# Retention score matmuls: one moving operand over the high and low query parts for the late key block, and the matching score evacuation on the vector engine

A Trainium2 kernel in raw Bass, reviewed for correctness before it was run.

## The reference

~~~python
import math
import jax
import jax.numpy as jnp
from jax import lax
import numpy as np
import jax, jax.numpy as jnp
D_MODEL = 2048
BATCH = 1
SEQ = 256
DEPTH = 1
D_MIX = D_MODEL
D_POOL = D_MIX // 2
POOL_WINDOWS = (2, 4, 8, 16)
N_POOL_GROUPS = len(POOL_WINDOWS)
POOL_GROUP = D_POOL // N_POOL_GROUPS
D_ATTN = D_MIX - D_POOL
HEAD_DIM = 128
N_HEADS = D_ATTN // HEAD_DIM
IDX_HEADS = 16
IDX_DIM = 64
TOPK_MAX = 256
Q_BLOCK = 128
D_FF = 5632
CONV_WIDTH = 3
EPS = 1e-6
D_IN = D_POOL + 3 * D_ATTN + IDX_HEADS * IDX_DIM + IDX_DIM + IDX_HEADS
def rmsnorm(x, g):
    xf = x.astype(jnp.float32)
    y = xf * lax.rsqrt(jnp.mean(xf * xf, axis=-1, keepdims=True) + EPS)
    return (y * g.astype(jnp.float32)).astype(x.dtype)
def pool_mixer(u, pool_w, pool_scale):
    B, S, C = u.shape
    uf = u.astype(jnp.float32)
    csum = jnp.concatenate([jnp.zeros((B, 1, C), jnp.float32), jnp.cumsum(uf, axis=1)], axis=1)
    t = jnp.arange(S)
    outs = []
    for gi, w in enumerate(POOL_WINDOWS):
        lo = jnp.maximum(t + 1 - w, 0)
        cnt = (t + 1 - lo).astype(jnp.float32)[None, :, None]
        c_g = csum[:, :, gi * POOL_GROUP:(gi + 1) * POOL_GROUP]
        mean = (c_g[:, 1:] - c_g[:, lo]) / cnt
        outs.append(mean - uf[:, :, gi * POOL_GROUP:(gi + 1) * POOL_GROUP])
    d = jnp.stack(outs, axis=2).astype(u.dtype)
    y = jnp.einsum('bsgc,gcd->bsgd', d, pool_w).reshape(B, S, C)
    return y * pool_scale
def dsa_attention(q, k, v, q_idx, k_idx, w_idx):
    B, S, H, Dh = q.shape
    topk = min(TOPK_MAX, S // 4)
    n_blocks = S // Q_BLOCK
    key_pos = jnp.arange(S)
    scale = Dh ** -0.5
    neg = jnp.finfo(jnp.float32).min
    def one_block(blk):
        start = blk * Q_BLOCK
        qb = lax.dynamic_slice_in_dim(q, start, Q_BLOCK, axis=1)
        qib = lax.dynamic_slice_in_dim(q_idx, start, Q_BLOCK, axis=1)
        wb = lax.dynamic_slice_in_dim(w_idx, start, Q_BLOCK, axis=1)
        q_pos = start + jnp.arange(Q_BLOCK)
        rel = jax.nn.relu(jnp.einsum('bthd,bsd->bths', qib.astype(jnp.float32), k_idx.astype(jnp.float32)))
        iscore = jnp.einsum('bths,bth->bts', rel, wb.astype(jnp.float32))
        causal = key_pos[None, :] <= q_pos[:, None]
        iscore = jnp.where(causal[None], iscore, neg)
        _, sel = lax.top_k(iscore, topk)
        valid = sel <= q_pos[None, :, None]
        k_sel = jax.vmap(lambda kb, ib: kb[ib])(k, sel)
        v_sel = jax.vmap(lambda vb, ib: vb[ib])(v, sel)
        s = jnp.einsum('bthd,btjhd->bhtj', qb, k_sel).astype(jnp.float32) * scale
        s = jnp.where(valid[:, None], s, neg)
        p = jax.nn.softmax(s, axis=-1).astype(v.dtype)
        return jnp.einsum('bhtj,btjhd->bthd', p, v_sel)
    out = lax.map(one_block, jnp.arange(n_blocks, dtype=jnp.int32))
    return jnp.transpose(out, (1, 0, 2, 3, 4)).reshape(B, S, H * Dh)
def conv_ffn(h, w_up, conv_w, conv_b, w_down):
    B, S, _ = h.shape
    up = h @ w_up
    up_p = jnp.pad(up, ((0, 0), (CONV_WIDTH - 1, 0), (0, 0)))
    c = conv_b + sum(conv_w[j] * up_p[:, j:j + S] for j in range(CONV_WIDTH))
    gate, val = jnp.split(c, 2, axis=-1)
    return (jax.nn.silu(gate) * val) @ w_down
def first_inputs(seed: int = 0) -> dict:
    key = jax.random.key(seed)
    ks = jax.random.split(key, 14)
    f32 = jnp.float32
    nrm = lambda k, shape, s: jax.random.normal(k, shape, f32) * s
    return {
        "x": nrm(ks[0], (BATCH, SEQ, D_MODEL), 1.0),
        "attn_norm_g": 1.0 + nrm(ks[1], (D_MODEL,), 0.02),
        "w_in": nrm(ks[2], (D_MODEL, D_IN), D_MODEL ** -0.5),
        "pool_w": nrm(ks[3], (N_POOL_GROUPS, POOL_GROUP, POOL_GROUP), POOL_GROUP ** -0.5),
        "pool_scale": 1.0 + nrm(ks[4], (D_POOL,), 0.02),
        "q_norm_g": 1.0 + nrm(ks[5], (HEAD_DIM,), 0.02),
        "k_norm_g": 1.0 + nrm(ks[6], (HEAD_DIM,), 0.02),
        "w_out": nrm(ks[7], (D_MIX, D_MODEL), D_MIX ** -0.5),
        "ffn_norm_g": 1.0 + nrm(ks[8], (D_MODEL,), 0.02),
        "w_up": nrm(ks[9], (D_MODEL, 2 * D_FF), D_MODEL ** -0.5),
        "conv_w": nrm(ks[10], (CONV_WIDTH, 2 * D_FF), CONV_WIDTH ** -0.5),
        "conv_b": nrm(ks[11], (2 * D_FF,), 0.01),
        "w_down": nrm(ks[12], (D_FF, D_MODEL), D_FF ** -0.5),
    }
def first_block(x, attn_norm_g, w_in, pool_w, pool_scale, q_norm_g, k_norm_g, w_out,
              ffn_norm_g, w_up, conv_w, conv_b, w_down):
    B, S, _ = x.shape
    for _layer in range(DEPTH):
        h = rmsnorm(x, attn_norm_g)
        z = h @ w_in
        o = 0
        u_pool = z[..., o:o + D_POOL]; o += D_POOL
        q = z[..., o:o + D_ATTN].reshape(B, S, N_HEADS, HEAD_DIM); o += D_ATTN
        k = z[..., o:o + D_ATTN].reshape(B, S, N_HEADS, HEAD_DIM); o += D_ATTN
        v = z[..., o:o + D_ATTN].reshape(B, S, N_HEADS, HEAD_DIM); o += D_ATTN
        q_idx = z[..., o:o + IDX_HEADS * IDX_DIM].reshape(B, S, IDX_HEADS, IDX_DIM); o += IDX_HEADS * IDX_DIM
        k_idx = z[..., o:o + IDX_DIM]; o += IDX_DIM
        w_idx = z[..., o:o + IDX_HEADS] * (IDX_HEADS ** -0.5) * (IDX_DIM ** -0.5)
        q = rmsnorm(q, q_norm_g)
        k = rmsnorm(k, k_norm_g)
        y_pool = pool_mixer(u_pool, pool_w, pool_scale)
        y_attn = dsa_attention(q, k, v, q_idx, k_idx, w_idx)
        x = x + jnp.concatenate([y_pool, y_attn], axis=-1) @ w_out
        x = x + conv_ffn(rmsnorm(x, ffn_norm_g), w_up, conv_w, conv_b, w_down)
    return x
DEPTH_2 = 2
N_MIXERS = 2
N_FOX_LAYERS = (DEPTH_2 + 1) // 2
N_RET_LAYERS = DEPTH_2 // 2
FOX_HEAD_DIM = 128
FOX_HEADS = D_MODEL // FOX_HEAD_DIM
FOX_WIDTH = FOX_HEADS * FOX_HEAD_DIM
FOX_BLOCK = 128
FOX_IN_COLS = 4 * FOX_WIDTH + FOX_HEADS
RET_QK_DIM = 256
RET_HEADS = D_MODEL // RET_QK_DIM
RET_V_DIM = 2 * RET_QK_DIM
RET_QK_WIDTH = RET_HEADS * RET_QK_DIM
RET_V_WIDTH = RET_HEADS * RET_V_DIM
RET_CHUNK = 128
RET_IN_COLS = 2 * RET_QK_WIDTH + 2 * RET_V_WIDTH
ROPE_BASE = 10000.0
LN_EPS = 1e-5
GN_EPS = 1e-6
QK_EPS = 1e-6
DEEPNORM_ALPHA = (2.0 * DEPTH_2) ** 0.25
DEEPNORM_BETA = (8.0 * DEPTH_2) ** -0.25
def layer_norm(x, g, b):
    xf = x.astype(jnp.float32)
    mu = jnp.mean(xf, axis=-1, keepdims=True)
    var = jnp.mean(jnp.square(xf - mu), axis=-1, keepdims=True)
    y = (xf - mu) * lax.rsqrt(var + LN_EPS) * g.astype(jnp.float32) + b.astype(jnp.float32)
    return y.astype(x.dtype)
def rms_norm(x, g):
    xf = x.astype(jnp.float32)
    y = xf * lax.rsqrt(jnp.mean(jnp.square(xf), axis=-1, keepdims=True) + QK_EPS) * g.astype(jnp.float32)
    return y.astype(x.dtype)
def group_norm_heads(x):
    mu = jnp.mean(x, axis=-1, keepdims=True)
    var = jnp.mean(jnp.square(x - mu), axis=-1, keepdims=True)
    return (x - mu) * lax.rsqrt(var + GN_EPS)
def rotary(t):
    S, d = t.shape[1], t.shape[-1]
    inv_freq = ROPE_BASE ** (-jnp.arange(0, d, 2, dtype=jnp.float32) / d)
    ang = jnp.arange(S, dtype=jnp.float32)[:, None] * inv_freq[None, :]
    cos = jnp.cos(ang)[None, :, None, :]
    sin = jnp.sin(ang)[None, :, None, :]
    t1, t2 = t[..., : d // 2], t[..., d // 2:]
    return jnp.concatenate([t1 * cos - t2 * sin, t1 * sin + t2 * cos], axis=-1)
def fox_branch(x, w_in, b_f, q_gain, k_gain, w_out):
    B, S, _ = x.shape
    proj = jnp.einsum('bsd,de->bse', x, w_in)
    q, k, v, gate, f_logit = jnp.split(
        proj, [FOX_WIDTH, 2 * FOX_WIDTH, 3 * FOX_WIDTH, 4 * FOX_WIDTH], axis=-1)
    def heads(t):
        return t.reshape(B, S, FOX_HEADS, FOX_HEAD_DIM).transpose(0, 2, 1, 3)
    q = rms_norm(heads(q), q_gain)
    k = rms_norm(heads(k), k_gain)
    v = heads(v)
    log_f = jax.nn.log_sigmoid((f_logit + b_f).astype(jnp.float32))
    c = jnp.cumsum(log_f, axis=1).transpose(0, 2, 1)
    n_blocks = S // FOX_BLOCK
    q_blocks = q.reshape(B, FOX_HEADS, n_blocks, FOX_BLOCK, FOX_HEAD_DIM).transpose(2, 0, 1, 3, 4)
    c_blocks = c.reshape(B, FOX_HEADS, n_blocks, FOX_BLOCK).transpose(2, 0, 1, 3)
    key_pos = jnp.arange(S)
    scale = FOX_HEAD_DIM ** -0.5
    def attend_block(args):
        qb, cb, blk = args
        s = jnp.einsum('bhqd,bhkd->bhqk', qb, k).astype(jnp.float32) * scale
        s = s + cb[..., :, None] - c[..., None, :]
        q_pos = blk * FOX_BLOCK + jnp.arange(FOX_BLOCK)
        s = jnp.where(key_pos[None, :] <= q_pos[:, None], s, -jnp.inf)
        p = jax.nn.softmax(s, axis=-1).astype(v.dtype)
        return jnp.einsum('bhqk,bhkd->bhqd', p, v)
    o = lax.map(attend_block, (q_blocks, c_blocks, jnp.arange(n_blocks)))
    o = o.transpose(1, 0, 3, 2, 4).reshape(B, S, FOX_WIDTH)
    y = o * jax.nn.silu(gate)
    return jnp.einsum('bse,ed->bsd', y, w_out)
def retention_branch(x, w_in, w_out):
    B, S, _ = x.shape
    proj = jnp.einsum('bsd,de->bse', x, w_in)
    q, k, v, gate = jnp.split(
        proj, [RET_QK_WIDTH, 2 * RET_QK_WIDTH, 2 * RET_QK_WIDTH + RET_V_WIDTH], axis=-1)
    q = rotary(q.reshape(B, S, RET_HEADS, RET_QK_DIM).astype(jnp.float32))
    k = rotary(k.reshape(B, S, RET_HEADS, RET_QK_DIM).astype(jnp.float32)) * (RET_QK_DIM ** -0.5)
    v = v.reshape(B, S, RET_HEADS, RET_V_DIM).astype(jnp.float32)
    log_gamma = jnp.log1p(-jnp.exp2(-5.0 - jnp.arange(RET_HEADS, dtype=jnp.float32)))
    pos = jnp.arange(RET_CHUNK, dtype=jnp.float32)
    diff = pos[:, None] - pos[None, :]
    intra_decay = jnp.where(diff >= 0,
                            jnp.exp(jnp.maximum(diff, 0.0)[None] * log_gamma[:, None, None]),
                            0.0)
    query_decay = jnp.exp((pos[None, :] + 1.0) * log_gamma[:, None])
    key_decay = jnp.exp((RET_CHUNK - 1.0 - pos[None, :]) * log_gamma[:, None])
    chunk_decay = jnp.exp(RET_CHUNK * log_gamma)
    n_chunks = S // RET_CHUNK
    def chunks(t):
        return t.reshape(B, n_chunks, RET_CHUNK, RET_HEADS, t.shape[-1]).transpose(1, 0, 3, 2, 4)
    def step(R, inp):
        qc, kc, vc = inp
        inner = jnp.einsum('bhqd,bhkd->bhqk', qc, kc) * intra_decay[None]
        o = (jnp.einsum('bhqk,bhkv->bhqv', inner, vc)
             + jnp.einsum('bhqd,bhdv->bhqv', qc, R) * query_decay[None, :, :, None])
        R = (R * chunk_decay[None, :, None, None]
             + jnp.einsum('bhkd,bhkv->bhdv', kc * key_decay[None, :, :, None], vc))
        return R, o
    R0 = jnp.zeros((B, RET_HEADS, RET_QK_DIM, RET_V_DIM), jnp.float32)
    _, o = lax.scan(step, R0, (chunks(q), chunks(k), chunks(v)))
    o = o.transpose(1, 0, 3, 2, 4)
    o = group_norm_heads(o).reshape(B, S, RET_V_WIDTH).astype(gate.dtype)
    y = o * jax.nn.silu(gate)
    return jnp.einsum('bse,ed->bsd', y, w_out)
def second_inputs(seed: int = 0) -> dict:
    key = jax.random.key(seed)
    ks = jax.random.split(key, 10)
    std_in = D_MODEL ** -0.5
    fox_col_scale = jnp.ones((FOX_IN_COLS,), jnp.float32).at[2 * FOX_WIDTH:3 * FOX_WIDTH].set(DEEPNORM_BETA)
    ret_col_scale = jnp.ones((RET_IN_COLS,), jnp.float32).at[
        2 * RET_QK_WIDTH:2 * RET_QK_WIDTH + RET_V_WIDTH].set(DEEPNORM_BETA)
    x = jax.random.normal(ks[0], (BATCH, SEQ, D_MODEL), jnp.float32)
    fox_w_in = jax.random.normal(ks[1], (N_FOX_LAYERS, D_MODEL, FOX_IN_COLS), jnp.float32) * std_in * fox_col_scale
    fox_b_f = 3.0 + 0.5 * jax.random.normal(ks[2], (N_FOX_LAYERS, FOX_HEADS), jnp.float32)
    fox_q_gain = 1.0 + 0.02 * jax.random.normal(ks[3], (N_FOX_LAYERS, FOX_HEAD_DIM), jnp.float32)
    fox_k_gain = 1.0 + 0.02 * jax.random.normal(ks[4], (N_FOX_LAYERS, FOX_HEAD_DIM), jnp.float32)
    fox_w_out = (jax.random.normal(ks[5], (N_FOX_LAYERS, FOX_WIDTH, D_MODEL), jnp.float32)
                 * (FOX_WIDTH ** -0.5) * DEEPNORM_BETA)
    ret_w_in = jax.random.normal(ks[6], (N_RET_LAYERS, D_MODEL, RET_IN_COLS), jnp.float32) * std_in * ret_col_scale
    ret_w_out = (jax.random.normal(ks[7], (N_RET_LAYERS, RET_V_WIDTH, D_MODEL), jnp.float32)
                 * (RET_V_WIDTH ** -0.5) * DEEPNORM_BETA)
    ln_gain = 1.0 + 0.02 * jax.random.normal(ks[8], (DEPTH_2, D_MODEL), jnp.float32)
    ln_bias = 0.02 * jax.random.normal(ks[9], (DEPTH_2, D_MODEL), jnp.float32)
    return {"x": x, "fox_w_in": fox_w_in, "fox_b_f": fox_b_f, "fox_q_gain": fox_q_gain,
            "fox_k_gain": fox_k_gain, "fox_w_out": fox_w_out, "ret_w_in": ret_w_in,
            "ret_w_out": ret_w_out, "ln_gain": ln_gain, "ln_bias": ln_bias}
def second_block(x, fox_w_in, fox_b_f, fox_q_gain, fox_k_gain, fox_w_out, ret_w_in, ret_w_out,
              ln_gain, ln_bias):
    h = x
    for i in range(DEPTH_2):
        j = i // N_MIXERS
        if i % N_MIXERS == 0:
            y = fox_branch(h, fox_w_in[j], fox_b_f[j], fox_q_gain[j], fox_k_gain[j], fox_w_out[j])
        else:
            y = retention_branch(h, ret_w_in[j], ret_w_out[j])
        h = layer_norm(DEEPNORM_ALPHA * h + y, ln_gain[i], ln_bias[i])
    return h
def setup_inputs(seed=0):
    out = dict(first_inputs(seed))
    for name, value in second_inputs(seed + 1).items():
        if name != "x":
            out[name + "_2"] = value
    return out
def reference(
    x, attn_norm_g, w_in, pool_w, pool_scale, q_norm_g, k_norm_g, w_out, ffn_norm_g, w_up,
    conv_w, conv_b, w_down, fox_w_in_2, fox_b_f_2, fox_q_gain_2, fox_k_gain_2, fox_w_out_2,
    ret_w_in_2, ret_w_out_2, ln_gain_2, ln_bias_2,
):
    x = first_block(
        x, attn_norm_g, w_in, pool_w, pool_scale, q_norm_g, k_norm_g, w_out, ffn_norm_g, w_up,
        conv_w, conv_b, w_down,
    )
    return second_block(
        x, fox_w_in_2, fox_b_f_2, fox_q_gain_2, fox_k_gain_2, fox_w_out_2, ret_w_in_2,
        ret_w_out_2, ln_gain_2, ln_bias_2,
    )
_drawn_inputs = setup_inputs
def setup_inputs(seed=0):
    import zlib
    import numpy as np
    out = dict(_drawn_inputs(seed))
    spreads = {}
    factors = {'pool_scale': 4.675,
     'q_norm_g': 8.0,
     'k_norm_g': 8.0,
     'ffn_norm_g': 4.061,
     'conv_b': 8.0,
     'fox_b_f_2': 3.858,
     'fox_q_gain_2': 8.0,
     'fox_k_gain_2': 8.0}
    for name, (base, spread) in spreads.items():
        noise = np.random.default_rng([zlib.crc32(name.encode()), seed]).standard_normal(out[name].shape)
        drawn = base * np.exp(spread * noise) if base else spread * noise
        out[name] = jnp.asarray(drawn.astype(out[name].dtype))
    for name, factor in factors.items():
        out[name] = (out[name] * factor).astype(out[name].dtype)
    return out
~~~

## The kernel before

This version passed the check below.

Parts that the change does not touch are left out, as marked.

~~~python
import numpy as np
import concourse.bass as bass
from concourse import mybir
from contextlib import ExitStack
F32 = mybir.dt.float32
F32R = mybir.dt.float32r
ALU = mybir.AluOpType
ACT = mybir.ActivationFunctionType
AX = mybir.AxisListType.X
P = 128
S = 256
TOK = S // P
D = 2048
KT = D // P
COL = 512
KC = 2
CH = KT // KC
NOUT = D // COL
HD = 128
EPS = 1e-6
LN_EPS = 1e-5
GN_EPS = 1e-6
NEG = -1e30
TAKEN = -3e38
D_POOL = 1024
POOL_W = (2, 4, 8, 16)
POOL_HEAD = 16
IDX_HEADS, IDX_DIM = 16, 64
TOPK = 64
ATT_HEADS = 8
D_IN = 5200
C_Q, C_K, C_V, C_QI, C_KI = 1024, 2048, 3072, 4096, 5120
NARROW = IDX_DIM + IDX_HEADS
NARROW_K = 8
FORGET_PAD = 64
FORGET_LO = 32
WARM_START, WARM_NORM = 10, 16
LONG_FIRST = 4
HELD = 8
D_FF = 5632
PAIRS = D_FF // COL
FOX_HEADS = 16
GROUP = 4
FOX_GROUPS = FOX_HEADS // GROUP
RET_HEADS, RET_QK, RET_V = 8, 256, 512
RET_PAIR = 2
RET_GROUPS = RET_HEADS // RET_PAIR
ALPHA = (2.0 * 2) ** 0.25
RAW = 4
SPLIT = 4
LEAD = SPLIT - 1
STRIDE, TAIL_STRIDE = 5, 2
TAIL = 3 * TAIL_STRIDE + 6
HALF_AT = 8
RET_STRIDE, RET_TAIL_STRIDE = 10, 8
V_LO_AT = 25
TURN_AT, RET_TURN_AT = 26, 29
QK_HI_AT, QK_LO_AT = 37, 38
TURN_PER_SLOT = 4
HEAD_LATE = {1: 3, 2: 1, 3: 1}
GATE_AT = 1
Y_MOVE_AT, Y_PART_AT = 8, 14
QUAD = 32
OUT_PARTS = ((0, 0, D // 2), (0, D // 2, D // 2), (1, 0, D // 2), (1, D // 2, COL), (1, 3 * COL, COL))
L1_CHUNKS = 16 + 2 + 16 + 24 + 16 + 24 + 8 + 8
L1_BLOCKS = 2 + 1 + 2 + 3 + 8 + 3 + 4 + 8
FFN_IN, FFN_OUT = 2 * CH, NOUT * 2
FOX_IN, FOX_OUT = 4 * CH, NOUT * 2
RET_IN, RET_OUT = 6 * CH, NOUT * 4
# ... lines 70 to 72 left out
TOTAL = RET_0 + RET_GROUPS * (RET_IN + RET_OUT)
FFN_B = L1_BLOCKS
FOX_B = FFN_B + PAIRS * 6 + 4
FOX_PER = 8
RET_B = FOX_B + 1 + FOX_GROUPS * FOX_PER + 5
INDEX_AT = {5 + k: (2 * k, 2 * k + 1) for k in range(IDX_HEADS // 2)}
POOL_AT = 14
FIRST_HALF = L1_BLOCKS % 2
# ... lines 81 to 94 left out
def constants():
# ... lines 96 to 110 left out
    return {
# ... lines 112 to 114 left out
        "rotary": np.ascontiguousarray(rot.reshape(P, -1), dtype=np.float32),
        "decay": np.ascontiguousarray(dec.reshape(P, -1), dtype=np.float32),
    }
def mixers_kernel(nc, x, x_cols, w_in_narrow, fox_w_forget, w_in, pool_w, w_out, w_up, w_down, fox_w_in, fox_b_f, fox_w_out,
# ... lines 119 to 121 left out
    with ctx:
        def sb(name, shape, dt=F32):
            return ctx.enter_context(nc.sbuf_tensor(name, shape, dt))
        def sem(name):
            return ctx.enter_context(nc.semaphore(name))
# ... lines 127 to 136 left out
        squares_out = z[:, 0:4, :, :].rearrange("p b t c -> p (b t c)").rearrange("p (t d) -> p t d", t=TOK)
        qk_at = nc.sbuf_base
        qk = sb("qk", [P, TOK, 8, HD])
        tmp = sb("tmp", [P, 4 * COL])
        qT = sb("qT", [P, 2, S])
        kT = sb("kT", [P, 2, S])
        s_sb = sb("s_sb", [P, 3 * P])
        heads = sb("heads", [P, 2 * COL])
        y_sb = heads[:].rearrange("p (t c) -> p t c", t=TOK)
# ... lines 146 to 170 left out
        stats = sb("stats", [P, TOK, 4, 6])
        mv = sb("mv", [P, TOK, 2])
        row_sums = sb("row_sums", [P, TOK, NOUT])
        row_stat = sb("row_stat", [P, TOK, 4])
        ln_sums, ln_squares = sb("ln_sums", [P, TOK, NOUT]), sb("ln_squares", [P, TOK, NOUT])
        ln_stat = sb("ln_stat", [P, 4, TOK])
        spare = z[:, 4:6, :, :].rearrange("p b t c -> p (b t c)")
        pool_in = z[:, 2:6, :, :].rearrange("p b t c -> p (b t c)")[:, 0:8 * (S + 2)].rearrange("p (f s) -> p f s", f=8)
        sum_odd = tmp[:, 0:4 * (S + 8)].rearrange("p (f s) -> p f s", f=4)
        sum_even = qk[:].rearrange("p t h c -> p (t h c)")[:, 0:4 * (S + 4)].rearrange("p (f s) -> p f s", f=4)
        gate_cols = z[:, 3, :, :].rearrange("p t c -> p (t c)").rearrange("p (f s) -> p f s", f=GROUP)
        kwT, wT, diag, rbc = (spare[:, (2 + k) * S:(3 + k) * S] for k in range(4))
        fT = spare[0:FOX_HEADS, 0:5 * S].rearrange("p (a s) -> p a s", a=5)
        table = sb("table", [P, RET_HEADS * 3 * P])
        rel = table[:, 12 * P:18 * P].rearrange("p (b c) -> p b c", b=2)
        isc = table[:, 18 * P:21 * P]
        kiT = table[:, 21 * P:23 * P]
        arena_at = nc.sbuf_base
        arena = sb("arena", [P, 6144 + KT])
        def part(at, *shape):
            n = int(np.prod(shape))
            names = "abc"[:len(shape)]
            kw = dict(zip(names, shape))
            return arena[:, at:at + n].rearrange(f"p ({' '.join(names)}) -> p {' '.join(names)}", **kw)
        qiT, poolT, pw = part(0, 8, S), part(2048, 8, S), part(4096 + KT, 8, 256)
        up = [part(a * 4 * (S + 2), 4, S + 2) for a in range(2)]
        conv = [part(2064 + a * 4 * S, 4, S) for a in range(2)]
        th = part(4112, 4, S)
        gbc = part(0, 2, D)
        att_gain, xT = arena[:, 0:KT], part(KT, KT, S)
        decay_rows = arena[:, 0:FOX_HEADS * S]
        c_dram = nc.dram_tensor("forget_sums", [FOX_HEADS, S], F32)
        rp = arena[:, 4096:6144]
        up_turned = z[:, 2:4, :, :].rearrange("p a t (f b c) -> p a t f b c", f=4, b=P // QUAD)
        qkT = qk[:].rearrange("p t h c -> p (t h c)").rearrange("p (g s) -> p g s", g=8)
        def squares_of(buffer):
            return buffer.rearrange("p (t g b c) -> p t g b c", t=TOK, g=8, b=P // QUAD)
        fox_turned, ret_turned = squares_of(spare), squares_of(rp)
        gate_turned = z[:, 4, :, :].rearrange("p t (f b c) -> p t f b c", f=GROUP, b=P // QUAD)
        y_turned = z[:, 4:6, :, :].rearrange("p h t (k b c) -> p h t k b c", k=4, b=P // QUAD)
        y_cols = heads[:].rearrange("p (k s) -> p k s", k=4)
        def square(squares, k, g0, n):
            b, a = k % 4, k // 4
            out = qkT[QUAD * b:QUAD * (b + 1), g0:g0 + n, :].rearrange("p g (t a c) -> p t a g c", t=TOK, a=4)[:, :, a]
            return out, squares[QUAD * a:QUAD * (a + 1), :, g0:g0 + n, b, :]
        def rounded(name, at, *shape):
            return nc.alloc_sbuf_tensor_at(name, [P, *shape], F32R, offset=at)
        v_hi = rounded("v_hi", z_at + 2 * TOK * COL * 4, RET_PAIR, TOK, COL)
        v_lo = rounded("v_lo", arena_at, RET_PAIR, TOK, COL)
        s_hi, s_lo = (rounded(n, arena_at + D * 4 + k * 3 * P * 4, 3 * P) for k, n in enumerate(("s_hi", "s_lo")))
        qk_hi, qk_lo = rounded("qk_hi", arena_at + 4096 * 4, 8, S), rounded("qk_lo", qk_at, 8, S)
        acc_banks = ctx.enter_context(nc.psum_tensor("acc", [P, 4, COL], F32))
        mix_banks = ctx.enter_context(nc.psum_tensor("mix", [P, 4, COL], F32))
        acc = [[acc_banks[:, 2 * b + t, :] for t in range(TOK)] for b in range(2)]
        M = [mix_banks[:, b, :] for b in range(4)]
        G_FFN, G_POOL, G_Q, G_K, G_FQ, G_FK, G_LG, G_LB = 0, 16, 24, 25, 26, 27, 28, 44
        G_FOX4 = 60
        VECTORS = 68
        raw_full = [sem(f"raw_full{k}") for k in range(RAW)]
        hi_done, lo_done = sem("hi_done"), sem("lo_done")
        used = sem("used")
        drained = [sem("drained0"), sem("drained1")]
        x_full, c_full = [sem(f"x_full{k}") for k in range(CH)], sem("c_full")
        rows_full = sem("rows_full")
        g_full, v_full, b_full = sem("g_full"), sem("v_full"), sem("b_full")
        first_raw, first_x, first_hi, first_lo = (sem("first_" + n) for n in ("raw", "x", "hi", "lo"))
        second_raw = sem("second_raw")
        xn_ready = sem("xn_ready")
        ssq_done = sem("ssq_done")
        xt_mm, xt_hi, xt_lo = sem("xt_mm"), sem("xt_hi"), sem("xt_lo")
        ones_set, first_row = sem("ones_set"), sem("first_row")
        dve = sem("dve_chain")
        dve_n = [0]
        idx_mm, qi_copied = sem("idx_mm"), sem("qi_copied")
        half_done, half_copied, half_out = sem("half_done"), sem("half_copied"), sem("half_out")
        rel_mm, rel_sb, rel_add = sem("rel_mm"), sem("rel_sb"), sem("rel_add")
        d_full, rbc_mm, rbc_sb, ki_part, ki_full, w_full = (sem(n) for n in (
            "diag_full", "rbc_mm", "rbc_sb", "ki_part", "ki_full", "w_full"))
        xt_aff, ln_centred, ln_scaled = (sem(n) for n in ("xt_aff", "ln_centred", "ln_scaled"))
        ln_shift, ln_row, ln_square = sem("ln_shift"), sem("ln_row"), sem("ln_square")
        ln_first_t, ln_first_hi, ln_first_aff, ln_first_lo = (sem("ln_first_" + n) for n in ("t", "hi", "aff", "lo"))
        f_rows = sem("f_rows")
        c_ready, out_ready = sem("c_ready"), sem("out_ready")
        pooled, py_mm, py_hi, py_lo = (sem(n) for n in ("pooled", "py_mm", "py_hi", "py_lo"))
        out_sem = sem("out_sem")
        row_mm, row_add, row_mean = sem("row_mm"), sem("row_add"), sem("row_mean")
        row_var, row_eps, row_pow, row_centred = (sem("row_" + n) for n in ("var", "eps", "pow", "centred"))
        f_step, f_mm = sem("f_step"), sem("f_mm")
        want, got, added, pc = sem("power_want"), sem("power_got"), sem("power_added"), sem("power_const")
        W_RET = 4 + FOX_GROUPS + 1
        class Att:
            def __init__(self, p):
                self.gated = sem(p + "gated")
                self.tanh = sem(p + "tanh")
                self.masked, self.inverse = sem(p + "masked"), sem(p + "inverse")
                if p == "fox_":
                    self.turned, self.q_moved, self.k_moved = (sem(p + n) for n in ("turned", "q_moved", "k_moved"))
                    self.gate_moved = sem(p + "gate_moved")
                else:
                    self.normed, self.qk_mm, self.qk_sb = (sem(p + n) for n in ("normed", "qk_mm", "qk_sb"))
                self.biased = sem(p + "biased")
                self.s_mm, self.maxed, self.exped = sem(p + "s_mm"), sem(p + "maxed"), sem(p + "exped")
                self.p_mm, self.p_sb = sem(p + "p_mm"), sem(p + "p_sb")
# ... lines 274 to 280 left out
        r_qk_lo = sem("r_qk_lo")
        r_v_lo, r_s_parts = sem("r_v_lo"), sem("r_s_parts")
        r_t, r_y, r_y_mm, r_hi, r_lo = (sem("r_" + n) for n in ("t", "y", "y_mm", "hi", "lo"))
        r_y_turned, r_y_moved = sem("r_y_turned"), sem("r_y_moved")
# ... lines 285 to 310 left out
        def _(sp):
# ... lines 312 to 330 left out
            def x_rows(k):
                c = slice(k * COL, (k + 1) * COL)
                sp.dma_start(res[:, :, c], x_v[:, :, c]).then_inc(rows_full, 16)
            for k, s in ((0, first_raw), (1, raw_full[0])):
# ... lines 335 to 481 left out
        def _(pe):
# ... lines 483 to 552 left out
            def xt(phase, j):
# ... lines 554 to 561 left out
                for k in range(2):
                    for t in range(TOK):
                        apart = phase == 3 and j == 0
                        c = t * P if apart else k * S + t * P
                        done = nc.tensor.transpose(M[3 * k if apart else j % 4][:, c:c + P],
                                                   res[:, t, (2 * j + k) * P:(2 * j + k + 1) * P], ident[:])
                    if apart and k == 0:
                        done.then_inc(ln_first_t, 1)
                done.then_inc(xt_mm, 1)
# ... lines 571 to 661 left out
            ATT_AT = {0: "T", 1: "S", 3: "PT", 4: "V"}
            def att_slots(A, n, group, blk0, stride=STRIDE, late=0):
                def step(s):
                    for h in range(GROUP):
                        if s - late - stride * h in ATT_AT:
                            att_step(A, ATT_AT[s - late - stride * h], n.plus(h), h, group, blk0)
                return step
            def att_tail(g, blk, y0, step, y0_last, lo, phase):
# ... lines 670 to 679 left out
            def columns_block(g, free, banks, step, slot=0, phase=None, halved=False, first=FIRST_HALF):
                def part(c, order):
                    at = (g.base + c) % SPLIT
                    for n, (k, half) in enumerate(order):
# ... lines 684 to 690 left out
                        for f in (2 * half, 2 * half + 1):
                            cols_of = slice(k * COL + f * P, k * COL + (f + 1) * P)
                            o = banks[:, f, :].rearrange("p (a s) -> p a s", a=2)
                            if kt > 0:
# ... lines 695 to 760 left out
            def indexer(s):
# ... lines 762 to 776 left out
                for t in range(TOK):
                    for h in pair:
                        half = slice(IDX_DIM * (h % 2), IDX_DIM * (h % 2 + 1))
                        done = mm(M[h % 2][:, t * P:(1 + 2 * t) * P], qiT[half, h // 2, t * P:(t + 1) * P],
                                  kiT[half, 0:(t + 1) * P], True, True)
# ... lines 782 to 814 left out
            B = Count(FFN_B)
# ... lines 816 to 827 left out
                             Count(d, 1, i).at(), d == 1)
            g, blk = Count(FOX_0 - 2 * FFN_OUT - FFN_IN), Count(FOX_B - 14)
            in_block(g, blk, none, 0)
            columns_block(g.plus(8), [[(rbc_sb, 2)], []], mix_banks, none)
            pe.wait_ge(u_lo, PAIRS - 1)
            out_blocks(g.plus(16), blk.plus(2), 4, 4, none, 0)
            pe.wait_ge(u_lo, PAIRS)
            out_blocks(Count(FOX_0 - FFN_OUT), Count(FOX_B - 8), 0, 2, none, 0)
            pe.wait_ge(u_lo, PAIRS + 1)
            last_out(Count(FOX_0 - 4), Count(FOX_B - 4), 2, 2)
            def forget(s):
                if s == 11:
                    pe.wait_ge(c_ready, 1)
                    pe.wait_ge(xt_lo, 24)
                    for t in range(TOK):
                        done = nc.tensor.transpose(M[0][:, t * 16:(t + 1) * 16], cT[:, t * P:(t + 1) * P],
                                                   ident[0:FOX_HEADS, 0:FOX_HEADS])
                    done.then_inc(f_mm, 1)
            in_block(Count(FOX_0), Count(FOX_B), none, 0, build=2)
            forget_block(Count(FOX_0 + 8), Count(FOX_B + 1))
            def gate_block(g, blk, step, slot):
                columns_block(g, [[blk.plus(-2)], [blk.plus(-1)]], acc_banks, step, slot, halved=True, first=blk.base % 2)
            for b in range(1, 3):
                in_block(Count(FOX_0 + 1 + 8 * b), Count(FOX_B + 1 + b), forget, 8 * b)
            in_block(Count(FOX_0 + 25), Count(FOX_B + 4), forget, 24)
            per = FOX_IN + FOX_OUT
            def fox_group(i):
                g = Count(FOX_0 + 1 + FOX_IN - per, per, i)
                blk = Count(FOX_B + 5 - FOX_PER, FOX_PER, i)
                n = Count(-4, 4, i)
                step = att_slots(fox, n, Count(i - 1), blk, STRIDE, HEAD_LATE[i])
                for b in range(3):
                    in_block(g.plus(8 * b), blk.plus(b), step, 8 * b)
                if i < FOX_GROUPS - 1:
                    in_block(g.plus(24), blk.plus(3), step, 24)
                    pe.wait_ge(fox.y_lo, n.at(4))
                    out_blocks(g.plus(32), blk.plus(4), 0, 4, none, 0)
                    return
                gate_block(g.plus(24), blk.plus(3), step, 24)
                pe.wait_ge(fox.y_lo, n.at(4))
                step = att_slots(fox, Count(FOX_HEADS - 4), Count(FOX_GROUPS - 1), blk.plus(5), TAIL_STRIDE)
                att_tail(g.plus(32), blk.plus(5), 0, step, 4, (fox.y_lo, FOX_HEADS), 3)
            for i in range(1, FOX_GROUPS):
                fox_group(i)
            def ret_step(what, n, h, group, blk0, tail):
                if what == "S":
                    if h == 0:
                        all_out(pe, blk0)
                    pe.wait_ge(r_qk_lo, group.at(1))
                    if h > 0 and tail:
                        pe.wait_ge(r_lo, n.at())
                    for o, keys, queries in ((M[2][:, 0:S], slice(0, P), slice(0, S)), (M[2][:, S:S + P], slice(P, S), slice(P, S))):
                        for dt in range(2):
                            q, k = 2 * h + dt, 4 + 2 * h + dt
                            mm(o, qk_hi[:, k, keys], qk_hi[:, q, queries], dt == 0, False)
                            mm(o, qk_hi[:, k, keys], qk_lo[:, q, queries], False, False)
                            done = mm(o, qk_lo[:, k, keys], qk_hi[:, q, queries], False, dt == 1)
                    done.then_inc(r_s_mm, 1)
                elif what == "O":
                    pe.wait_ge(r_st, n.at(1))
                    pe.wait_ge(r_v_lo, n.at(1))
                    if h > 0:
                        pe.wait_ge(r_t, n.at())
                    for c, bank, t in ((0, 0, 0), (1, 1, 0), (2, 1, 1)):
                        sh, sl = s_hi[:, c * P:(c + 1) * P], s_lo[:, c * P:(c + 1) * P]
                        vh, vl = v_hi[:, h, t, :], v_lo[:, h, t, :]
                        mm(M[bank][:], sh, vh, c < 2, False)
                        mm(M[bank][:], sh, vl, False, False)
                        done = mm(M[bank][:], sl, vh, False, c != 1)
                    done.then_inc(r_o_mm, 1)
                elif what == "Y":
                    pe.wait_ge(r_y, n.at(1))
                    for k in range(4):
                        for t in range(TOK):
                            c = (k % 2) * S + t * P
                            done = nc.tensor.transpose(M[2 + k // 2][:, c:c + P], y_sb[:, t, k * P:(k + 1) * P], ident[:])
                    done.then_inc(r_y_mm, 1)
            def ret_slots(n, group, blk0, tail=False):
                at, stride = ({2: "S", 4: "O", 7: "Y"}, RET_TAIL_STRIDE) if tail else ({2: "S", 4: "O"}, RET_STRIDE)
                def step(s):
                    for h in range(RET_PAIR):
                        if s - stride * h in at:
                            ret_step(at[s - stride * h], n.plus(h), h, group, blk0, tail)
                return step
            warm(WARM_NORM, ident[:], ident[:])
            xt(3, 0)
            xt(3, 1)
            in_block(Count(RET_0), Count(RET_B), none, 0, build=3)
            for b in range(1, 6):
                if b >= 4:
                    pe.wait_ge(r_v_lo, b - 3)
                in_block(Count(RET_0 + 8 * b), Count(RET_B + b), none, 8 * b)
            per = RET_IN + RET_OUT
            def ret_group(i):
                last = i is None
                g = Count(RET_0 + RET_IN - per, per, i) if not last else Count(TOTAL - 2 * RET_OUT - RET_IN)
                blk = Count(RET_B + 6 - 10, 10, i) if not last else Count(RET_B + 10 * RET_GROUPS - 14)
                group = Count(-1, 1, i) if not last else Count(RET_GROUPS - 2)
                n = Count(-2, 2, i) if not last else Count(RET_HEADS - 4)
                step = ret_slots(n, group, blk)
                for b in range(6):
                    if b >= 4:
                        pe.wait_ge(r_v_lo, n.at(b - 1))
                    in_block(g.plus(8 * b), blk.plus(b), step, 8 * b)
                pe.wait_ge(r_lo, n.at(2))
                step = none
                if last:
                    step = ret_slots(Count(RET_HEADS - 2), Count(RET_GROUPS - 1), blk.plus(6), True)
# ... lines 936 to 969 left out
        def _(act):
# ... lines 971 to 1059 left out
            def att_step(A, what, n, h, gq, gk):
# ... lines 1061 to 1066 left out
                elif what == "P":
# ... lines 1068 to 1070 left out
                    for t in range(TOK):
                        c = slice(t * P, (1 + 2 * t) * P)
                        done = a_(p_sb[:, c], s_sb[:, c], ACT.Exp, bias=nmax[:, t:t + 1], accum_out=sums[:, t:t + 1])
                    done.then_inc(A.exped, 1)
                elif what == "C":
# ... lines 1076 to 1078 left out
                    a_(pT, M[2][:, 0:3 * P], ACT.Copy).then_inc(A.p_sb, 1)
            def att_slots(A, n, gq, gk, y0, gated, stride=STRIDE, late=0):
                def step(s):
                    s = s - late
                    for h in sorted(range(GROUP), key=lambda h: (s - stride * h != 2, h)):
                        m, r = n.plus(h), s - stride * h
# ... lines 1085 to 1104 left out
            def ret_move(group):
                def step(s):
# ... lines 1107 to 1113 left out
                    if s == QK_HI_AT:
                        act.wait_ge(r_qk_act, group.at(0, 2) + 1)
                        for g in range(0, 8, 4):
                            done = a_(qk_hi[:, g:g + 4, :], qkT[:, g:g + 4, :], ACT.Copy)
                        done.then_inc(r_qk_act, 1)
                return step
# ... lines 1120 to 1142 left out
            def by_halves(j):
                for k in range(KC):
# ... lines 1145 to 1148 left out
                    act.wait_ge(raw_full[j] if k else (first_raw, second_raw)[j], 16)
                    c = slice(k * COL, (k + 1) * COL)
                    a_(w_hi[:, j, c], raw[:, j, c], ACT.Copy).then_inc(hi_done if k else first_hi, 1)
            def copy_low(out, banks, g, done):
# ... lines 1153 to 1481 left out
        def _(v):
            V = nc.vector
# ... lines 1484 to 1508 left out
            def split_part(g, n):
                v.wait_ge(hi_done, g.at(1))
                hi, lo = parts(g)
                c = slice(n * COL, (n + 1) * COL)
                done = V.tensor_tensor(lo[:, c], raw[:, g.base % RAW, c], hi[:, c], ALU.subtract)
                if n == KC - 1:
                    done.then_inc(lo_done, 1)
            def add_out(g, blk, nb, sums_too=False, banks=None):
# ... lines 1517 to 1520 left out
                for t in range(TOK):
                    c = slice(nb * COL, (nb + 1) * COL)
                    if sums_too:
                        done = add_and_sum(t, nb, acc[par][t][:])
# ... lines 1525 to 1528 left out
            def add_and_sum(t, nb, o):
                c = slice(nb * COL, (nb + 1) * COL)
                return V.scalar_tensor_tensor(res[:, t, c], o, 1.0, res[:, t, c], ALU.mult, ALU.add,
                                              accum_out=ln_sums[:, t, nb:nb + 1])
# ... lines 1533 to 1625 left out
            NORM_LINKS = 6
            def att_slots(A, n, y0, forget, head0, mask, stride=STRIDE, late=0):
                def one(h, r):
                    m = n.plus(h)
                    if r == 0 and forget:
                        for t in range(TOK):
                            c = slice(t * P, (1 + 2 * t) * P)
                            done = V.tensor_tensor(mask[:, c], causal[:, c],
                                                   arena[:, bass.ds((head0 + h) * S, (t + 1) * P)], ALU.subtract)
                        done.then_inc(A.biased, 1)
                    elif r == 1:
# ... lines 1637 to 1641 left out
                        for t in range(TOK):
                            c = slice(t * P, (1 + 2 * t) * P)
                            if forget:
                                sc = c_nat[:, bass.ds(head0 + (t * FOX_HEADS + h), 1)]
                                done = V.scalar_tensor_tensor(s_sb[:, c], M[1][:, c], sc, mask[:, c], ALU.add, ALU.add)
                            else:
                                done = V.scalar_tensor_tensor(s_sb[:, c], M[1][:, c], HD ** -0.5, mask[:, c], ALU.mult, ALU.add)
                        Chain(A.masked, m, 1).link(done)
                        for t in range(TOK):
                            done = V.reduce_max(nmax[:, t:t + 1], s_sb[:, t * P:(1 + 2 * t) * P], AX, negate=True)
                        done.then_inc(A.maxed, 1)
                    elif r == 2:
                        v.wait_ge(A.exped, m.at(1))
                        Chain(A.inverse, m, 1).link(V.reciprocal(rinv[:], sums[:]))
                        for t in range(TOK):
                            c = slice(t * P, (1 + 2 * t) * P)
                            done = V.tensor_scalar(p_sb[:, c], p_sb[:, c], rinv[:, t:t + 1], 0.5 if forget else 1.0,
                                                   ALU.mult, ALU.mult)
# ... lines 1660 to 1670 left out
                def step(s, parts=range(6)):
                    s = s - late
                    for h in sorted(range(GROUP), key=lambda h: (s - stride * h != 2, h)):
                        if s - stride * h in parts:
# ... lines 1675 to 1723 left out
            def by_halves(j):
                for k in range(KC):
# ... lines 1726 to 1734 left out
                    else:
                        v.wait_ge(hi_done, j + 1)
                    c = slice(k * COL, (k + 1) * COL)
                    V.tensor_tensor(w_lo[:, j, c], raw[:, j, c], w_hi[:, j, c], ALU.subtract)\
                        .then_inc(lo_done if k else first_lo, 1)
# ... lines 1740 to 1761 left out
            def indexer(s):
# ... lines 1763 to 1778 left out
                for h in INDEX_AT.get(s, ()):
# ... lines 1780 to 1782 left out
                    for t in range(TOK):
                        c = slice(t * P, (1 + 2 * t) * P)
                        done = V.scalar_tensor_tensor(isc[:, c], rel[:, h % 2, c], w_idx[:, t, h:h + 1], isc[:, c],
                                                      ALU.mult, ALU.add)
# ... lines 1787 to 1799 left out
            def topk(s):
# ... lines 1801 to 1804 left out
                if s < 16 and s % 2 == 0:
                    for t in range(TOK):
                        c = slice(t * P, (1 + 2 * t) * P)
                        done = V.max(top8[:, t, :], isc[:, c])
                    link(done)
                elif s < 16:
                    for t in range(TOK):
                        c = slice(t * P, (1 + 2 * t) * P)
                        done = V.match_replace(isc[:, c], top8[:, t, :], isc[:, c], TAKEN)
                    link(done)
# ... lines 1815 to 1927 left out
            def low(n, y0, f=0, nf=4):
                v.wait_ge(u_hi, n.at(1))
                at = slice(y0 + f, y0 + f + nf)
                V.tensor_tensor(flat(y_lo[:, at, :]), flat(conv[1][:, f:f + nf, :]), flat(y_hi[:, at, :]), ALU.subtract)\
                    .then_inc(u_lo, 1)
# ... lines 1933 to 2121 left out
            normalise(COL, COL)
            xt_out(3, 1)
            split(g, 2)
            xt_out(3, 2)
            normalise(2 * COL, COL)
            def rotate(group, zr):
                ch = Chain(r_rot_chain, group, 7)
                def step(s):
                    if s == QK_LO_AT:
                        v.wait_ge(r_qk_act, group.at(1, 2))
                        for x in range(0, 8, 4):
                            done = V.tensor_tensor(qk_lo[:, x:x + 4, :], qkT[:, x:x + 4, :], qk_hi[:, x:x + 4, :], ALU.subtract)
                        done.then_inc(r_qk_lo, 1)
                    if s in (26, 28):
                        t = (s - 26) // 2
                        V.transpose(ret_turned[:, t].rearrange("p g b c -> p (g b c)"),
                                    qk[:, t, :, :].rearrange("p h c -> p (h c)")).then_inc(r_turned, 1)
                    if s not in (18, 20, 22, 24):
                        return
                    a, t = (s - 18) // 4, (s - 18) // 2 % 2
                    if s == 18:
                        block_out(v, zr)
                    m = rp.rearrange("p (x a h c) -> p x a h c", x=4, a=2, h=2)
                    src = z[:, a, t, :].rearrange("p (h f c) -> p h f c", h=2, f=2)
                    cos = rot[:, 0, t:t + 1, :].to_broadcast([P, 2, P])
                    sin = rot[:, 1, t:t + 1, :].to_broadcast([P, 2, P])
                    V.tensor_tensor(m[:, 0, a], src[:, :, 0, :], cos, ALU.mult)
                    V.tensor_tensor(m[:, 1, a], src[:, :, 1, :], sin, ALU.mult)
                    V.tensor_tensor(m[:, 2, a], src[:, :, 0, :], sin, ALU.mult)
                    ch.link(V.tensor_tensor(m[:, 3, a], src[:, :, 1, :], cos, ALU.mult))
                    dst = qk[:, t, 4 * a:4 * a + 4, :].rearrange("p (h f) c -> p h f c", h=2)
                    V.tensor_tensor(dst[:, :, 0, :], m[:, 0, a], m[:, 1, a], ALU.subtract)
                    done = V.tensor_tensor(dst[:, :, 1, :], m[:, 2, a], m[:, 3, a], ALU.add)
                    if s < 24:
                        ch.link(done)
                    else:
                        done.then_inc(r_rot, 1)
                        v.wait_ge(r_rot, group.at(1))
                return step
            def ret_slots(n, head0, tail=False):
                yh, yl, stride = (x_hi, x_lo, RET_TAIL_STRIDE) if tail else (y_hi, y_lo, RET_STRIDE)
                def step(s):
                    for h in range(RET_PAIR):
                        one(h, s - stride * h)
                def one(h, r):
                    m = n.plus(h)
                    if r == 2:
                        v.wait_ge(r_s_mm, m.at(1))
                        if h > 0:
                            v.wait_ge(r_o_mm, m.at())
                        decay = table[:, bass.ds((head0 + h) * (3 * P), 3 * P)]
                        V.tensor_tensor(s_hi[:], M[2][:, 0:3 * P], decay, ALU.mult)
                        V.tensor_tensor(s_sb[:], M[2][:, 0:3 * P], decay, ALU.mult).then_inc(r_s_parts, 1)
                        v.wait_ge(r_s_parts, m.at(1))
                        V.tensor_tensor(s_lo[:], s_sb[:], s_hi[:], ALU.subtract).then_inc(r_st, 1)
                    elif r == 4:
                        v.wait_ge(r_o_mm, m.at(1))
                        if h > 0:
                            v.wait_ge(r_y, m.at())
                        ch = Chain(r_chain, m, 1)
                        for t in range(TOK):
                            done = V.bn_stats(stats[:, t, 0, :], M[t][:])
                        ch.link(done)
                        V.memset(small[:, 3:4], 0.0)
                        for t in range(TOK):
                            done = V.bn_aggr(mv[:, t, :], stats[:, t, 0, :])
                        power(m.plus(W_RET), done)
                        for t in range(TOK):
                            done = V.scalar_tensor_tensor(tmp[:, (2 + t) * COL:(3 + t) * COL], M[t][:], mv[:, t, 0:1],
                                                          z[:, 4 + h, t, :], ALU.subtract, ALU.mult)
                        done.then_inc(r_t, 1)
                    elif r == 7 and not tail:
                        v.wait_ge(r_y, m.at(1))
                        for t in range(TOK):
                            done = V.transpose(z[:, 4 + h, t, :], y_sb[:, t, :])
                        done.then_inc(r_y_turned, 1)
                    elif r == Y_PART_AT and not tail:
                        v.wait_ge(r_hi, m.at(1))
                        V.scalar_tensor_tensor(yl[:, 4 * h:4 * h + 4, :], y_cols, 0.5, yh[:, 4 * h:4 * h + 4, :],
                                               ALU.mult, ALU.subtract).then_inc(r_lo, 1)
                    elif r == 7:
                        v.wait_ge(r_hi, m.at(1))
                        for k in range(2):
                            t = 4 * h + 2 * k
                            done = V.scalar_tensor_tensor(yl[:, t:t + 2, :].rearrange("p k s -> p (k s)"), M[2 + k][:], 0.5,
                                                          yh[:, t:t + 2, :].rearrange("p k s -> p (k s)"),
                                                          ALU.mult, ALU.subtract)
                        done.then_inc(r_lo, 1)
                return step
            def value_low(blk):
                def step(s):
                    if s in (V_LO_AT, V_LO_AT + 8):
                        h = (s - V_LO_AT) // 8
                        block_out(v, blk.plus(h))
                        for t in range(TOK):
                            done = V.tensor_tensor(v_lo[:, h, t, :], acc[blk.plus(h).base % 2][t][:], v_hi[:, h, t, :], ALU.subtract)
                        done.then_inc(r_v_lo, 1)
                return step
            v.wait_ge(b_full, 32)
            g = Count(RET_0)
            first_block(3, g)
            v.wait_ge(xn_ready, NOUT + 1)
            def residual(s):
                if s in (8, 10, 12, 14):
                    t = (s - 8) // 4
# ... lines 2227 to 2258 left out
            def row_add_out(t, nb):
                v.wait_ge(row_mm, NOUT * t + nb + 1)
                c = slice(nb * COL, (nb + 1) * COL)
                if t == 0:
                    V.scalar_tensor_tensor(res[:, t, c], row_bank(nb), 1.0, res[:, t, c], ALU.mult, ALU.add,
# ... lines 2264 to 2315 left out
NAMES = ["w_in", "pool_w", "w_out", "w_up", "w_down", "fox_w_in_2", "fox_b_f_2", "fox_w_out_2",
         "ret_w_in_2", "ret_w_out_2", "ln_gain_2", "ln_bias_2"]
def kernel(**inputs):
# ... lines 2319 to 2338 left out
    arrays["in_vectors"] = np.ascontiguousarray(np.concatenate([np.asarray(v).reshape(-1, P) for v in (
        inputs["ffn_norm_g"], inputs["pool_scale"], inputs["q_norm_g"], inputs["k_norm_g"],
        inputs["fox_q_gain_2"], inputs["fox_k_gain_2"], inputs["ln_gain_2"][0], inputs["ln_bias_2"][0])]
        + [np.tile(np.asarray(inputs[n]).reshape(-1, QUAD), (1, P // QUAD)) for n in ("fox_q_gain_2", "fox_k_gain_2")]).T)
# ... lines 2343 to 2345 left out
    for name, a in arrays.items():
        args.append(nc.dram_tensor(name, a.shape, mybir.dt.from_np(a.dtype), kind="ExternalInput").ap())
    args.append(nc.dram_tensor("y", (1, S, D), F32, kind="ExternalOutput").ap())
# ... lines 2349 to 2352 left out
~~~

## The change

The retention scores are built from high and low float32r parts as three products. For the late key block, the change views `qk_lo` and `qk_hi` as one strided tensor, `qk_parts`, so a single 256-column matmul yields both the high-by-low and the high-by-high product in the two halves of a PSUM region. The low-by-high product is then accumulated onto the first half. The vector engine adds the two halves, applies the decay and splits the result into `s_hi` and `s_lo` as before.

~~~diff
--- before.py
+++ after.py
@@ -218,8 +218,11 @@
         v_hi = rounded("v_hi", z_at + 2 * TOK * COL * 4, RET_PAIR, TOK, COL)
         v_lo = rounded("v_lo", arena_at, RET_PAIR, TOK, COL)
         s_hi, s_lo = (rounded(n, arena_at + D * 4 + k * 3 * P * 4, 3 * P) for k, n in enumerate(("s_hi", "s_lo")))
         qk_hi, qk_lo = rounded("qk_hi", arena_at + 4096 * 4, 8, S), rounded("qk_lo", qk_at, 8, S)
+        apart = (arena_at - qk_at) // 4 + 4096
+        qk_parts = rounded("qk_parts", arena_at + (4096 + 8 * S - 2 * apart) * 4, 2, apart)[:, :, apart - 8 * S:]\
+            .rearrange("p a (g s) -> p a g s", g=8)
         acc_banks = ctx.enter_context(nc.psum_tensor("acc", [P, 4, COL], F32))
         mix_banks = ctx.enter_context(nc.psum_tensor("mix", [P, 4, COL], F32))
         acc = [[acc_banks[:, 2 * b + t, :] for t in range(TOK)] for b in range(2)]
         M = [mix_banks[:, b, :] for b in range(4)]
@@ -875,14 +878,19 @@
                         all_out(pe, blk0)
                     pe.wait_ge(r_qk_lo, group.at(1))
                     if h > 0 and tail:
                         pe.wait_ge(r_lo, n.at())
-                    for o, keys, queries in ((M[2][:, 0:S], slice(0, P), slice(0, S)), (M[2][:, S:S + P], slice(P, S), slice(P, S))):
-                        for dt in range(2):
-                            q, k = 2 * h + dt, 4 + 2 * h + dt
-                            mm(o, qk_hi[:, k, keys], qk_hi[:, q, queries], dt == 0, False)
-                            mm(o, qk_hi[:, k, keys], qk_lo[:, q, queries], False, False)
-                            done = mm(o, qk_lo[:, k, keys], qk_hi[:, q, queries], False, dt == 1)
+                    early, late = slice(0, P), slice(P, S)
+                    low_high = M[2][:, S:2 * S].rearrange("p (a s) -> p a s", a=2)
+                    for dt in range(2):
+                        q, k = 2 * h + dt, 4 + 2 * h + dt
+                        mm(M[2][:, 0:S], qk_hi[:, k, early], qk_hi[:, q, :], dt == 0, False)
+                        mm(M[2][:, 0:S], qk_hi[:, k, early], qk_lo[:, q, :], False, False)
+                        mm(M[2][:, 0:S], qk_lo[:, k, early], qk_hi[:, q, :], False, dt == 1)
+                    for dt in range(2):
+                        q, k = 2 * h + dt, 4 + 2 * h + dt
+                        mm(low_high, qk_hi[:, k, late], qk_parts[:, :, q, late], dt == 0, False)
+                        done = mm(low_high[:, 0, :], qk_lo[:, k, late], qk_hi[:, q, late], False, dt == 1)
                     done.then_inc(r_s_mm, 1)
                 elif what == "O":
                     pe.wait_ge(r_st, n.at(1))
                     pe.wait_ge(r_v_lo, n.at(1))
@@ -2169,11 +2177,17 @@
                         v.wait_ge(r_s_mm, m.at(1))
                         if h > 0:
                             v.wait_ge(r_o_mm, m.at())
                         decay = table[:, bass.ds((head0 + h) * (3 * P), 3 * P)]
-                        V.tensor_tensor(s_hi[:], M[2][:, 0:3 * P], decay, ALU.mult)
-                        V.tensor_tensor(s_sb[:], M[2][:, 0:3 * P], decay, ALU.mult).then_inc(r_s_parts, 1)
-                        v.wait_ge(r_s_parts, m.at(1))
+                        V.tensor_copy(s_sb[:, S:], M[2][:, S + P:2 * S]).then_inc(r_s_parts, 1)
+                        V.tensor_tensor(s_hi[:, 0:S], M[2][:, 0:S], decay[:, 0:S], ALU.mult)
+                        V.tensor_tensor(s_sb[:, 0:S], M[2][:, 0:S], decay[:, 0:S], ALU.mult)
+                        v.wait_ge(r_s_parts, m.at(0, 3) + 1)
+                        V.tensor_tensor(s_sb[:, S:], M[2][:, S:S + P], s_sb[:, S:], ALU.add).then_inc(r_s_parts, 1)
+                        v.wait_ge(r_s_parts, m.at(0, 3) + 2)
+                        V.tensor_tensor(s_hi[:, S:], s_sb[:, S:], decay[:, S:], ALU.mult)
+                        V.tensor_tensor(s_sb[:, S:], s_sb[:, S:], decay[:, S:], ALU.mult).then_inc(r_s_parts, 1)
+                        v.wait_ge(r_s_parts, m.at(1, 3))
                         V.tensor_tensor(s_lo[:], s_sb[:], s_hi[:], ALU.subtract).then_inc(r_st, 1)
                     elif r == 4:
                         v.wait_ge(r_o_mm, m.at(1))
                         if h > 0:
~~~

## The check

The check is the build for the chip, then a run in the instruction-level simulator with its race detector on. The run must end, and the outputs must be finite and agree with the reference within bounds. The ways it can end:

A. it passes
B. a data race: two accesses to the same memory (SBUF, PSUM or DRAM) that nothing orders, a PSUM bank conflict among them
C. a semaphore race: a wait that different increments can meet, or an increment or clear that is not ordered with a wait and can change what the wait sees
D. deadlock or hang: instructions wait on each other for ever, whether the build finds the cycle, the simulator stops, or the run times out
E. NaN or inf turns up in an output or on the way
F. wrong values: finite, but they differ from the reference by more than the check allows
G. a read of memory that was never written or still holds another tile's data, or an access out of bounds
H. the build refuses the kernel: no space, an operand or instruction that the hardware rules do not allow, or a check of the builder such as low-precision accumulation
I. the chip stops the program with an error

## The review, before the run

**Address of `qk_parts`.** Element `[a, apart - 8*S + j]` lies at word `arena_at/4 + 4096 - (1-a)*apart + j`. For a=1 that is `qk_hi`. For a=0, substituting `apart`, it is `qk_at/4 + j`, which is `qk_lo`. So half 0 receives k_hi·q_lo and half 1 receives k_hi·q_hi. The extra `qk_lo`·`qk_hi` matmul goes to `low_high[:, 0, :]`. All three products are present once.

**Bounds.** The start is `2*qk_at - arena_at - 8192` bytes. The visible tensors from `qk` to `arena` total about 39 KB, plus the omitted small ones. The weight, residual and `z` buffers probably put `qk_at` above 100 KB, so the start should be positive. `apart` is then about 14k to 21k elements, below the 16-bit step limit the Trainium skill's SBUF page describes. The later dimension stays inside its declared row of `2*apart`.

**PSUM bank M[2].** The first group (columns 0:256) finishes both `dt` passes before the second group's `start` clears the bank's bits, so no partial sum is lost. The second group starts over columns 256:512, and its half-width matmul then adds onto set bits. The matmul that carries the `stop` writes only half 0. The skill's PSUM page says `last_mm` has no effect on the chip, and `columns_block` already uses an `a=2` output view.

Columns 384:512 are newly used. In the tail, "Y" also fills M[2], and head 1's "S" waits on `r_lo`. Otherwise "O" waits on `r_st`, which follows all vector reads of M[2], before the next "S".

**Operands of "S".** The bytes read are the same as before. `pe.wait_ge(r_qk_lo, group.at(1))` covers both parts, because the low part is made after `r_qk_act`. The next rotation overwrites them only after the vector engine has passed `r_s_mm` for both heads (slots 2 and 12, against 18).

**Semaphore `r_s_parts`.** There are three increments per head: copy, add and in-place multiply. The waits are 3n+1, 3n+2 and 3(n+1). Only the vector engine increments or waits on it in the code shown. `group.at(0, 2) + 1` is existing use of the same form.

**Vector hazards.**
- Copy then add on `s_sb[:, S:]` is separated by the +1 wait.
- Add then the two multiplies is separated by the +2 wait.
- The final subtract is behind the third increment. The two unmarked column 0:S writes are earlier in the same in-order queue; the old code relied on that for `s_hi`.
- Reuse of `s_hi`, `s_lo` and `s_sb` across heads is behind `r_o_mm`, which follows `r_st`.
- `V.tensor_tensor(s_hi[:, S:], s_sb[:, S:], ...)` reads `s_sb`, and the next instruction overwrites it with no wait. This is write-after-read on one in-order engine. The skill's VectorE page says a held next op starts after the pipe empties; its measured stale case is read-after-write. `rotate` does link after such reads, so this is the place that deserves the least trust.

**Builder.** `qk_parts` is read by matmuls but never written under its own name. A float32r producer check that looks by tensor could object, though with no writers it most likely has nothing to reject. `decay[:, 0:S]` slices an already dynamic view, which only adds a constant. Output and moving shapes agree at [128, 2, 128].

**Races by extent.** The strided operand spans `tmp`, `heads` and `table`. A detector using bounding ranges would see conflicts. The column-sliced `res[:, :, c]` loads already interleave that way, so exact footprints are likely.

**Numerics.** The same three products are summed in a slightly different order in fp32. `s_lo` is still the exact remainder of the decayed score. Nothing uninitialised is read: all 512 columns are written before use.

Chances: A 68%, B 13%, C 1%, D 1%, E 1%, F 3%, G 3%, H 9%, I 1%.

Forecast: A

## The result

The version read memory that it had not written, or went out of bounds.

~~~text
RuntimeError: Attempt to read data for sbuf tensor qk_parts_55 (id: 55) accessed memory that's potentially conflicting with
  - qk_hi_53 (line 217, 
~~~

## The repair

A later version passed the same check. Against the failing version:

~~~diff
--- before.py
+++ after.py
@@ -212,22 +212,22 @@
         def square(squares, k, g0, n):
             b, a = k % 4, k // 4
             out = qkT[QUAD * b:QUAD * (b + 1), g0:g0 + n, :].rearrange("p g (t a c) -> p t a g c", t=TOK, a=4)[:, :, a]
             return out, squares[QUAD * a:QUAD * (a + 1), :, g0:g0 + n, b, :]
         def rounded(name, at, *shape):
             return nc.alloc_sbuf_tensor_at(name, [P, *shape], F32R, offset=at)
         v_hi = rounded("v_hi", z_at + 2 * TOK * COL * 4, RET_PAIR, TOK, COL)
         v_lo = rounded("v_lo", arena_at, RET_PAIR, TOK, COL)
         s_hi, s_lo = (rounded(n, arena_at + D * 4 + k * 3 * P * 4, 3 * P) for k, n in enumerate(("s_hi", "s_lo")))
-        qk_hi, qk_lo = rounded("qk_hi", arena_at + 4096 * 4, 8, S), rounded("qk_lo", qk_at, 8, S)
         apart = (arena_at - qk_at) // 4 + 4096
         qk_parts = rounded("qk_parts", arena_at + (4096 + 8 * S - 2 * apart) * 4, 2, apart)[:, :, apart - 8 * S:]\
             .rearrange("p a (g s) -> p a g s", g=8)
+        qk_lo, qk_hi = qk_parts[:, 0, :, :], qk_parts[:, 1, :, :]
         acc_banks = ctx.enter_context(nc.psum_tensor("acc", [P, 4, COL], F32))
         mix_banks = ctx.enter_context(nc.psum_tensor("mix", [P, 4, COL], F32))
         acc = [[acc_banks[:, 2 * b + t, :] for t in range(TOK)] for b in range(2)]
         M = [mix_banks[:, b, :] for b in range(4)]
         G_FFN, G_POOL, G_Q, G_K, G_FQ, G_FK, G_LG, G_LB = 0, 16, 24, 25, 26, 27, 28, 44
         G_FOX4 = 60
         VECTORS = 68
         raw_full = [sem(f"raw_full{k}") for k in range(RAW)]
         hi_done, lo_done = sem("hi_done"), sem("lo_done")
~~~

## Which parts matter

Each of these was run through the same check:

- only the part of the repair at lines 225 to 225 (from `acc_banks = ctx.enter_context(nc.psum_tensor("acc", [P, 4, COL], F32))`) of the failing version: passed the check

## Why

The bytes that `qk_parts` reads have been written, but under other names. The change adds another float32r tensor, and its view covers the bytes of two that the kernel already had:

`qk_hi, qk_lo = rounded("qk_hi", arena_at + 4096 * 4, 8, S), rounded("qk_lo", qk_at, 8, S)`

`qk_parts = rounded("qk_parts", arena_at + (4096 + 8 * S - 2 * apart) * 4, 2, apart)[:, :, apart - 8 * S:]`

The address arithmetic is right. Counted in words, half 1 starts at `arena_at/4 + 6144 - 2*apart + apart + (apart - 2048)`, which is `arena_at/4 + 4096`, the start of `qk_hi`. Half 0 lies `apart` words lower, at `qk_at/4`, the start of `qk_lo`.

The order of events in a group is as follows. The scalar engine writes the high parts with `done = a_(qk_hi[:, g:g + 4, :], qkT[:, g:g + 4, :], ACT.Copy)`. The vector engine writes the low parts through `qk_lo[:, x:x + 4, :]` and increments `r_qk_lo`. The tensor engine passes `pe.wait_ge(r_qk_lo, group.at(1))`.

It first reads `qk_hi` and `qk_lo` under the names they were written with, in the early-key matmuls. It then reaches the only use of `qk_parts` in the failing version:

`mm(low_high, qk_hi[:, k, late], qk_parts[:, :, q, late], dt == 0, False)`

No instruction ever wrote through `qk_parts`. The simulator appears to attribute bytes to the tensor that wrote them, and it refuses the read: "Attempt to read data for sbuf tensor qk_parts_55 (id: 55) accessed memory that's potentially conflicting with - qk_hi_53 (line 217,". Line 217 of the failing version is the `return nc.alloc_sbuf_tensor_at(...)` inside `rounded`, through which all these tensors are made.

The repair has two edits. The inserted line is

`qk_lo, qk_hi = qk_parts[:, 0, :, :], qk_parts[:, 1, :, :]`

After it, the scalar and vector writes and every matmul read go through one tensor, at the same bytes and with the same indices. The run of parts decides: this line alone, inserted before `acc_banks`, passed.

The other edit removes the old `qk_hi, qk_lo = rounded(...)` line. With only the inserted line the two old allocations remained, unused under rebound names, and the check passed. The removal is therefore tidying. It also shows that an overlapping allocation is not refused for existing; what counts, as far as this run shows, is reading through one name bytes last written through another. The wide span of `qk_parts`, over `tmp`, `heads` and `table`, is not refused either.

The repair moves no byte, adds no wait and changes no product. It cures a mismatch of names that the checker enforces; by the code's addresses and waits there was no wrong data to cure. The PSUM regrouping, the `r_s_parts` counts and the new vector sequence are the same in the version that passed, so none of them is at fault.

The message is cut off after `qk_hi_53`. Whether it also listed `qk_lo`, or anything else, is not shown. The exact rule behind "potentially conflicting" is inferred from the message and the one part run.

## On a chip

Nothing shown suggests harm on a chip. By the code's arithmetic, `qk_parts` addresses exactly the bytes of `qk_lo` and `qk_hi`, in the same dtype and behind the same wait on `r_qk_lo`, and the repair keeps those addresses. This rests on the code; no chip run is shown.

## The review in hindsight

The review held the decisive fact and dismissed it: "`qk_parts` is read by matmuls but never written under its own name. A float32r producer check that looks by tensor could object, though with no writers it most likely has nothing to reject." It treated a missing writer as harmless and filed the doubt under the build (H, 9%). It did not ask what the simulator's tracking of written memory would make of a tensor that is read and never written.

Elsewhere it reasoned by address alone: "The bytes read are the same as before." It closed the question of uninitialised reads with "all 512 columns are written before use", which covers only PSUM and not the new SBUF operand.

The code gave a sign before any run. In the lines shown, the older `rounded` tensors are used under one name each: `v_lo`, `s_hi`, `s_lo`, `qk_hi` and `qk_lo` are written and read as themselves. Other shared regions, such as `qkT` or `rp`, are slices of one tensor. Among those lines, `qk_parts` is the first separate allocation that is read for data another allocation produced.

The address work, the semaphore counts, the PSUM order and the write-after-read worry all came out safe in the check, since the passing version keeps those lines.

## What to carry to other kernels

When a change adds a second allocation over existing bytes to obtain a new view, list the writers and readers by tensor name as well as by address. A tensor that is read and never written under its own name can be refused by the simulator, even when its addresses and waits are right. Allocate the wide tensor once and take the narrower names as slices of it; here that one line turned the failure into a pass.
